# A change to a kernel

A Trainium2 kernel in raw Bass. Each change is traced through the code before it is run; then its result is given, and at the end why.

## The inputs

From the reference program:

~~~python
D_MODEL = 1024
BATCH = 1
SEQ = 128
DEPTH = 2
DEC_BATCH = 1
DEC_SEQ = 256
PAST_LEN = 128
GRID_W = 64
N_HEAD_A = 4
HD_A = 64
DV_A = 2 * HD_A
WIDTH_A = N_HEAD_A * DV_A
N_HEAD_B = 4
DK_B = 128
DV_B = 128
WIDTH_B = N_HEAD_B * DV_B
N_HEAD_C = 8
N_KV_C = 2
HD_C = 64
WIDTH_C = N_HEAD_C * HD_C
N_BRANCH = 3
D_FF = 2816
CHUNK = 64
Q_BLOCK = 128
ROPE_THETA = 10000.0
EPS = 1e-6
COL_SIZES = (
    N_HEAD_A * 2 * HD_A, N_HEAD_A * 2 * HD_A, WIDTH_A,
    N_HEAD_B * DK_B, WIDTH_B, N_HEAD_B * DK_B, N_HEAD_B * DK_B, WIDTH_B,
    WIDTH_C, N_KV_C * HD_C, N_KV_C * HD_C,
    N_BRANCH * D_MODEL,
)
COL_SPLITS = tuple(int(s) for s in np.cumsum(COL_SIZES)[:-1])
D_IN = int(sum(COL_SIZES))
kernel_name = 'hybrid_diffusion_prefix_trunk_step'
_drawn_inputs = setup_inputs
def setup_inputs(seed: int = 0) -> dict:
    key = jax.random.key(seed)
    ks = jax.random.split(key, 32)
    nrm = jax.random.normal
    f32 = jnp.float32
    d = D_MODEL
    return {
        'x_prompt': nrm(ks[0], (BATCH, SEQ, d), f32),
        'x_sample': nrm(ks[1], (DEC_BATCH, DEC_SEQ, d), f32),
        'c': nrm(ks[2], (DEC_BATCH, d), f32),
        'cache_a_k': nrm(ks[3], (DEC_BATCH, DEPTH, PAST_LEN, N_HEAD_A, 2 * HD_A), f32),
        'cache_a_v': nrm(ks[4], (DEC_BATCH, DEPTH, PAST_LEN, N_HEAD_A, DV_A), f32),
        'state_hgrn': nrm(ks[5], (DEC_BATCH, DEPTH, 2, N_HEAD_B, DK_B, DV_B), f32),
        'cache_c_k': nrm(ks[6], (DEC_BATCH, DEPTH, PAST_LEN, N_KV_C, HD_C), f32),
        'cache_c_v': nrm(ks[7], (DEC_BATCH, DEPTH, PAST_LEN, N_KV_C, HD_C), f32),
        'c_ctx': nrm(ks[8], (d,), f32),
        'ada_w': nrm(ks[9], (DEPTH, d, 9 * d), f32) * d ** -0.5,
        'ada_b': 0.02 * nrm(ks[10], (DEPTH, 9 * d), f32),
        'norm_pre': 1.0 + 0.05 * nrm(ks[11], (DEPTH, 3, d), f32),
        'norm_post': 1.0 + 0.05 * nrm(ks[12], (DEPTH, 3, d), f32),
        'ffn_gate': nrm(ks[13], (DEPTH, 2, d, D_FF), f32) * d ** -0.5,
        'ffn_up': nrm(ks[14], (DEPTH, 2, d, D_FF), f32) * d ** -0.5,
        'ffn_down': nrm(ks[15], (DEPTH, 2, D_FF, d), f32) * D_FF ** -0.5,
        'w_in': nrm(ks[16], (DEPTH, d, D_IN), f32) * d ** -0.5,
        'diff_lambda': 0.1 * nrm(ks[17], (DEPTH, 4, HD_A), f32),
        'diff_subln': 1.0 + 0.05 * nrm(ks[18], (DEPTH, DV_A), f32),
        'hgrn_lb': 0.5 * nrm(ks[19], (2, DEPTH, N_HEAD_B * DK_B), f32),
        'hgrn_gnorm': 1.0 + 0.05 * nrm(ks[20], (DEPTH, DV_B), f32),
        'gqa_qnorm': 1.0 + 0.05 * nrm(ks[21], (DEPTH, HD_C), f32),
        'gqa_knorm': 1.0 + 0.05 * nrm(ks[22], (DEPTH, HD_C), f32),
        'w_branch_a': nrm(ks[23], (DEPTH, WIDTH_A, d), f32) * WIDTH_A ** -0.5,
        'w_branch_b': nrm(ks[24], (DEPTH, WIDTH_B, d), f32) * WIDTH_B ** -0.5,
        'w_branch_c': nrm(ks[25], (DEPTH, WIDTH_C, d), f32) * WIDTH_C ** -0.5,
        'w_out': nrm(ks[26], (DEPTH, d, d), f32) * d ** -0.5,
    }
def setup_inputs(seed=0):
    import zlib
    import numpy as np
    out = dict(_drawn_inputs(seed))
    spreads = {}
    factors = {'state_hgrn': 8.0, 'gqa_qnorm': 8.0}
    for name, (base, spread) in spreads.items():
        noise = np.random.default_rng([zlib.crc32(name.encode()), seed]).standard_normal(out[name].shape)
        drawn = base * np.exp(spread * noise) if base else spread * noise
        out[name] = __import__('jax').numpy.asarray(drawn.astype(out[name].dtype))
    for name, factor in factors.items():
        out[name] = (out[name] * factor).astype(out[name].dtype)
    return out
~~~

## The kernel

This version passes the check below. Parts that the changes do not touch are left out, as marked.

~~~python
from collections import namedtuple
from contextlib import ExitStack
import math
import numpy as np
import concourse.bass as bass
from concourse import mybir
D, SEQ, LAT, DEPTH, PAST = 1024, 128, 256, 2, 128
T = SEQ + LAT
NB = T // 128
KT = D // 128
FF = 2816
FT = FF // 128
# ... lines 13 to 20 left out
AQ, AK, AV, BQ, BI, BFF, BFB, BG, CQ, CK, CV = 0, 4, 8, 12, 16, 20, 24, 28, 32, 36, 37
P_TILES = 38
# ... lines 23 to 28 left out
class Seen:
# ... lines 30 to 33 left out
    def next(self, key, count=1):
        self.n[key] = self.n.get(key, 0) + count
        return self.n[key]
    def value(self, key, back=0):
        return self.n.get(key, 0) - back
def build(nc, io, out):
    f32, f32r, u8 = mybir.dt.float32, mybir.dt.float32r, mybir.dt.uint8
    ALU, ACT, AX = mybir.AluOpType, mybir.ActivationFunctionType, mybir.AxisListType
    MUL, ADD, SUB = ALU.mult, ALU.add, ALU.subtract
    ds = bass.ds
    base = 16512
    def at(name, shape, dt, offset):
        size = (int(np.prod(shape[1:])) * (1 if dt == u8 else 4) + 31) // 32 * 32
        return nc.alloc_sbuf_tensor_at(name, shape, dt, offset=offset), offset + size
# ... lines 48 to 54 left out
    R = o
# ... lines 56 to 58 left out
    proj, r = at("proj", [128, P_TILES, T], f32, R)
# ... lines 60 to 71 left out
    gates = in_proj("gates", AQ, 4, f32)
    gate_b = in_proj("gate_b", AK, 8, f32)
# ... lines 74 to 77 left out
    mg = [[(in_proj("mg_hi0", AQ, 4, f32r), in_proj("mg_lo0", BI, 4, f32r)),
           (in_proj("mg_hi1", CQ, 4, f32r), at("mg_lo1", [128, 4, T], f32r, S_IN)[0])][m // 4] for m in range(KT)]
    def acc(m):
        return acc_e[:, m, :] if m < 6 else acc_c[:, m - 6, :]
    Y = R_END
    y, o = at("y", [128, KT, T], f32, Y)
# ... lines 84 to 90 stand in the diff
    assert o <= Y_END
    rows, o = at("rows", [128, 3, 128], f32, Y)
    x_rows, o = at("x_rows", [128, NB, D], f32, o)
    first_w, o = at("first_w", [128, 16, 1024], f32, R)
# ... lines 95 to 166 left out
    mG, o = at("mG", [128, KT, 2], f32, o)
# ... lines 168 to 177 left out
    nmax, o = at("nmax", [128, 2, 2], f32, o)
    esum, o = at("esum", [128, 2, 2], f32, o)
    rsum, o = at("rsum", [128, 2], f32, o)
    ends, o = at("ends", [128, 2, HB * NB], f32, o)
# ... lines 182 to 188 stand in the diff
    r_q, o = at("r_q", [128, NB], f32, o)
    r_t, o = at("r_t", [128, NB], f32, o)
    assert o <= nc.sbuf_usable_end, (o, nc.sbuf_usable_end)
    ident, ones = con[:, C_ID:C_ID + 128], con[:, C_ONE:C_ONE + 128]
    head_ones, swap = con[:, C_HEAD:C_HEAD + 128], con[:, C_SWAP:C_SWAP + 128]
    with ExitStack() as ctx:
        def pb(name, shape):
            return ctx.enter_context(nc.psum_tensor(name, shape, f32))
        X = [pb("X0", [128, 2, 512]), pb("X1", [128, 2, 512])]
        Ab = pb("Ab", [128, 512])
        S5, S6, S7 = pb("S5", [128, 512]), pb("S6", [128, 512]), pb("S7", [128, 512])
        G = [Ab, S7, S5, S6]
        MOD = [Ab, S7]
        SPREAD = (S6[:, 0:T], S5[:, 0:T])
# ... lines 203 to 205 left out
        hi_ready = [sem(f"hi_ready{s}") for s in range(SPLIT)]
        lo_ready = [sem(f"lo_ready{s}") for s in range(SPLIT)]
        unit_done = [sem(f"unit_done{s}") for s in range(SPLIT)]
# ... lines 209 to 216 stand in the diff
                 "c_sq_ready c_sum_ready c_raw_ready c_root_ready a_ln_ready c_norm_done dup_ready dup_copied "
                 "rec_gate_ready f_ready logf_ready diag_in lev_free dec_ready exp_ready lev_ready lev_prod lev_taken "
                 "st_in st_exp q_dec_ready k_dec_ready kn_ready kn_copied st_ready st_taken o_ready o_taken bg_ready "
                 "sig_ready acc_ready mg_ready y_turned y_out_ready rows_out_ready tok_ready tok_root stored_a stored_c stored_s stored_y s_in_s ctx_c_in v_ready c_keys_ready").split()
        S = {n: sem(n) for n in names}
# ... lines 222 to 227 left out
        def weight(w, L, r0, nk, col, width, f=None):
# ... lines 229 to 231 left out
        def halves(L, w, col, dest, rhs, tag, tiles=KT, f=None):
            return [Unit("w", min(4, tiles - k0), 256, weight(io[w], L, k0 * 128, min(4, tiles - k0), col, 256, f), dest, k0,
# ... lines 234 to 242 left out
        def between(units, riders, first=0, rest=0):
            out_, n, r = units[:first], len(units) - first - rest, len(riders) // 2
            for j, u in enumerate(units[first:]):
# ... lines 246 to 248 left out
        def beside(units, riders, first=0, rest=0):
# ... lines 250 to 287 left out
        PHASES, W = {"first": ada(0, 1, 2) + ada(0, 0, 1)}, []
        for L in range(DEPTH):
# ... lines 290 to 303 left out
        ALL, TILE_OF, tiles = [], {}, 0
        BANK, TURN, turns = [], [], [0] * 4
        ALL = []
        for name, units in PHASES.items():
# ... lines 308 to 325 left out
        ALL = [(name, j) for name, j in ALL if name != "first"]
        PLACE = [*range(14), *range(18, 22)]
        READERS, BEHIND = {}, {}
        for name, units in PHASES.items():
# ... lines 330 to 332 left out
            last = [u for u in PHASES[L, ("up0", "fill", "up1")[n]] if u.kind == "w"][-1]
            y_units = [u for u in PHASES[L, ("down0", "out", "down1")[n]] if u.kind == "w"]
            if n == 1:
                READERS[name] = [last] * 9 + [y_units[1]] * 9
                behind = [last.n + 4 + j for j in range(9)] + [last.n + 14 + j // 3 for j in range(9)]
            else:
                READERS[name] = [last] * 11 + [y_units[18 + i] for i in (1, 1, 1, 1, 2, 2, 3)]
                behind = [last.n + 8 + j for j in range(11)]
# ... lines 341 to 360 left out
        ALL, RING = order, []
# ... lines 362 to 390 left out
        def _(sp):
            seen = Seen()
            def stream(n0, n1):
                for u in ALL[n0:n1]:
                    if u.raw >= RAW:
                        reader = READERS[u.raw_turn][u.raw - RAW]
                        sp.wait_ge(unit_done[reader.split], reader.split_turn + 1)
                    elif u.raw_turn:
                        before = RING[u.raw_turn * RAW + u.raw - RAW]
                        if before.kind == "w":
                            sp.wait_ge(lo_ready[before.split], before.split_turn + 1)
                        else:
                            sp.wait_ge(S["ada_used"], before.n + 1)
                    sp.dma_start(raw_of(u).rearrange("p (k c) -> p k c", c=u.width), u.src).then_inc(loaded[u.raw], 16)
# ... lines 405 to 426 left out
        def _(pool):
            seen = Seen()
            def lows(upto):
                for u in W[seen.value("low"):min(upto, len(W))]:
# ... lines 431 to 433 left out
                    for part in (slice(0, half), slice(half, 2 * half)):
                        ins = nc.gpsimd.tensor_tensor(slot(w_lo, u)[:, part], raw_of(u)[:, part], slot(w_hi, u)[:, part], SUB)
# ... lines 436 to 439 left out
            def rec_decays():
                pool.wait_ge(S["diag_in"], seen.next("diag_in"))
                for n, (l, half) in enumerate(ITEMS):
                    par, b = LEVELS[l], LEVELS[l] // 2
                    for d in range(2 if l else 0):
                        src = (b_f, b_b)[d][:, half * 768:half * 768 + 768].rearrange("p (n c) -> p n c", c=par)
                        dst = dec[d][:, :].rearrange("p (n c) -> p n c", c=par)
# ... lines 447 to 466 left out
        def _(pe):
# ... lines 468 to 492 left out
            def fill(count):
                for u in PHASES[L, "fill"][seen.next("fill", count) - count - 58 * L:][:count]:
                    if u.tag in (("ya", 0), ("yc", 0)):
                        pe.wait_ge(S["split_ready"], 3 * L + 1 + (u.tag[0] == "yc"))
                    gemm(u)
            def evicted(tag, m):
                for g in (TILE_OF[L, tag, m] - 1, TILE_OF[L, tag, m]):
                    pe.wait_ge(g_free[BANK[g]], TURN[g] + 1)
            def ada_unit(u):
                if u.raw < 0:
                    pe.wait_ge(loaded[RAW + u.n], 16)
                else:
                    pe.wait_ge(loaded[u.raw], 16 * (u.raw_turn + 1 + (RAW <= u.raw < RAW + 16)))
                g = u.n // KT
                if u.first and g >= 2:
                    pe.wait_ge(S["ada_copied"], g - 1)
                w = raw_of(u).rearrange("p (t q c) -> p q t c", q=4, c=32)
                for q in range(4):
                    mm = nc.tensor.matmul(MOD[g % 2][32 * q:32 * q + 32, 0:256].rearrange("p (t c) -> p t c", c=32),
                                          c_col[:, u.k0, :], w[:, q, :, :], start=u.first, stop=u.last, tile_position=(0, 32 * q))
                mm.then_inc(S["ada_used"], 1)
                if u.last:
                    seen.next("group")
            def stream(units, moving=None):
                units = list(units)
                if callable(moving):
                    head = [u for u in units if u.kind == "w"][:4]
                    moving(head)
                    units = [u for u in units if u not in head]
                    moving = None
                n = 0
                for u in units:
                    if u.kind == "ada":
                        ada_unit(u)
                        continue
                    if moving and n < len(moving) - 1:
                        pe.wait_ge(S[moving[0]], moving[1 + n])
                    n += 1
                    pe.wait_ge(lo_ready[u.split], u.split_turn + 1)
                    if u.first:
                        pe.wait_ge(x_free[u.dest], seen.next(("xf", u.dest)))
                    for m in range(2):
                        mm = product(X[u.dest][:, m, 0:T], u, m, u.k0, u.first, u.last)
                        if m == 0 and u.last and u.tag == ("y", 3):
                            mm.then_inc(S["half_done"], 1)
                    mm.then_inc(unit_done[u.split], 1)
            def by_tiles(head):
                def part(u, k):
                    if k % 4 == 0:
                        pe.wait_ge(lo_ready[u.split], u.split_turn + 1)
                        if u.first:
                            pe.wait_ge(x_free[u.dest], seen.next(("xf", u.dest)))
                    for m in range(2):
                        mm = product(X[u.dest][:, m, 0:T], u, m, u.k0, k == 0, k == KT - 1, (k % 4,))
                    if k % 4 == 3:
                        mm.then_inc(unit_done[u.split], 1)
                for k in range(4):
                    pe.wait_ge(S["h_ready"], seen.next("h_ready"))
                    part(head[0], k)
                    part(head[1], k)
                for k in range(4, KT):
                    pe.wait_ge(S["h_ready"], seen.next("h_ready"))
                    part(head[2], k)
                for k in range(4, KT):
                    part(head[3], k)
            def tokens(rows):
                return [rows[:, b * 128:b * 128 + 128] for b in range(NB)]
            def token_sums(dst, rows, start, stop):
                for b, r in enumerate(tokens(rows)):
                    mm = nc.tensor.matmul(dst[:, 0:NB], r, pick[:, NB - 1 - b:2 * NB - 1 - b], start=start and b == 0,
                                          stop=stop and b == NB - 1)
                return mm
            def spread(dst, col):
                for b in range(NB):
                    mm = nc.tensor.transpose(dst[:, b * 128:b * 128 + 128], col[:, b:b + 1].broadcast_to([128, 128]), ident)
# ... lines 568 to 594 stand in the diff
                for k in range(KT):
                    pe.wait_ge(S["x_sq_ready"], seen.next("x_sq_ready"))
                    mm = token_sums(S5, sq[:, k, :], k == 0, k == KT - 1)
                    if k % 2 and k // 2 < len(units):
                        ada_unit(units[k // 2])
                mm.then_inc(S["sum_ready"], 1)
                pe.wait_ge(S["r_ready"], seen.next("r_ready"))
                spread(SPREAD[0], r_t)
            def c_sum(t):
# ... lines 604 to 607 left out
                nc.tensor.matmul(S6[:, 0:T], head_ones, c_sq[:, t, :], start=True, stop=True).then_inc(S["c_sum_ready"], 1)
            def a_sums(h0):
                if h0:
                    pe.wait_ge(S["a_ln_ready"], 2 * L + 1)
                for h, d in ((h0, X[1][:, 1, 0:T]), (h0 + 1, S6[:, 0:T])):
# ... lines 613 to 746 left out
            def pairs_of_act():
                last = seen.next("act_ready", 11)
# ... lines 749 to 850 left out
        def _(act):
            seen = Seen()
            A = nc.scalar.activation
            def highs(upto):
                for u in W[seen.value("high"):min(upto, len(W))]:
# ... lines 856 to 859 left out
                    A(slot(w_hi, u), raw_of(u), ACT.Copy).then_inc(hi_ready[u.split], 1)
            def stream(units, output, behind=None):
                for u in units:
                    if u.kind == "w":
                        ends = output and u.last and u.tag[0] in ("gate", "y")
                        if ends:
                            output(u)
                        if u.tag != ("y", 3) or not u.last:
                            highs(u.n + SPLIT + 1)
                        if ends and behind:
                            behind(u)
# ... lines 871 to 880 left out
            def gate_out(u):
# ... lines 882 to 885 left out
                if kind == "ga" and m >= 4 or kind == "gc" and m < 4:
                    before = TILE_OF[L, "ya", (m + 4) % 8]
                    act.wait_ge(g_free[BANK[before]], TURN[before] + 1)
                if kind == "gc" and m >= 4:
                    act.wait_ge(S["gate_free"], 8 * L + m - 3)
                dst, m4 = (gate_b, m) if kind == "gb" else (gates, m % 4)
                A(dst[:, m4, :], G[BANK[g]][:, 0:T], ACT.Copy).then_inc(g_free[BANK[g]], 1)
                if m % 4 == 3:
                    act.wait_ge(g_free[BANK[g]], TURN[g] + 1)
                    four = dst[:, m4 - 3:m4 + 1, :]
                    A(four, four, ACT.Sigmoid).then_inc(S["gate_ready"], 1)
            def evicted(tag, m):
                for g in (TILE_OF[L, tag, m] - 1, TILE_OF[L, tag, m]):
                    act.wait_ge(g_free[BANK[g]], TURN[g] + 1)
            def inverse_root(parts, scale, dst, src):
                for out_, sums in parts:
                    ins = A(out_, sums, ACT.Ln, bias=eps[:, 0:1], scale=scale)
                ins.then_inc(S["act_step"], 1)
                act.wait_ge(S["act_step"], seen.next("act_step"))
                return A(dst, src, ACT.Exp, scale=-0.5)
            def root_of_sums(sums):
                A(r_q[:, :], sums, ACT.Sqrt, bias=eps[:, 0:1], scale=1.0 / D).then_inc(S["root_ready"], 1)
            def gap(units, upto):
                highs(upto)
                act.wait_ge(S["x_sum_made"], seen.next("x_sum_made"))
                root_of_sums(x_sum[:, :])
                act.wait_ge(S["ada_used"], units[:9][-1].n + 1)
# ... lines 913 to 917 left out
            def x_squares(k0, k1):
                for k in range(k0, k1):
                    act.wait_ge(S["x_ready"], seen.next("x_ready"))
                    A(sq[:, k, :], x[:, k, :], ACT.Square).then_inc(S["x_sq_ready"], 1)
            def h_highs(k0, k1):
                for k in range(k0, k1):
                    act.wait_ge(S["norm_ready"], seen.next("norm_ready"))
                    for g, (t0, t1) in enumerate(((0, SEQ), (SEQ, T))):
                        ins = A(h_hi[:, k, t0:t1], sq[:, k, t0:t1], ACT.Identity, bias=mB[:, k, g:g + 1])
                    ins.then_inc(S["hh_ready"], 1)
            def gate_silu(u):
                act.wait_ge(unit_done[u.split], u.split_turn + 1)
                act.wait_ge(S["act_ready"], seen.next("act_ready"))
# ... lines 931 to 939 stand in the diff
                    ins.then_inc(S["g_made"], 1)
                    seen.next("g_made")
# ... lines 942 to 948 stand in the diff
                        act.wait_ge(unit_done[u.split], u.split_turn + 1)
                        if i == 0:
                            act.wait_ge(S["mg_factor_made"], seen.next("mg_factor_made"))
# ... lines 952 to 955 left out
                    act.wait_ge(S["half_done"], halves_done)
                    squared(u, 6)
                    gated(u, 6)
                    gated_squared(6)
# ... lines 960 to 968 stand in the diff
                        for k in (2 * u.tag[1], 2 * u.tag[1] + 1):
                            gated_squared(k)
                return go, behind
# ... lines 972 to 975 left out
            def norm_of_c(n):
                if n == 2:
                    act.wait_ge(S["nat_copied"], seen.value("nat_copied"))
# ... lines 979 to 982 left out
                if n == 3:
                    evicted("p", CK)
                    A(c_sq[:, :, :], proj[:, CQ:CQ + 5, :], ACT.Square).then_inc(S["c_sq_ready"], 1)
# ... lines 986 to 989 left out
            def gates_of_b(n):
                if n in (0, 3):
                    z, bd = ((BFF, b_f), (BFB, b_b))[n // 3]
                    evicted("p", z + 3)
                    zz = proj[:, z:z + 4, :].rearrange("p h t -> p (h t)")
# ... lines 995 to 1000 left out
                if n == 8:
                    evicted("p", BG + 3)
                    A(proj[:, BQ:BQ + 4, :], proj[:, BQ:BQ + 4, :], ACT.Silu)
                    A(proj[:, BG:BG + 4, :], proj[:, BG:BG + 4, :], ACT.Silu).then_inc(S["bg_ready"], 1)
            def attention(kind):
# ... lines 1006 to 1012 left out
                def copy(n):
# ... lines 1014 to 1018 left out
                    A(pT[:, 0:cs, 0:w], X[n % 2][:, 0:cs, 0:w], ACT.Copy).then_inc(S["turned_copied"], 1)
# ... lines 1020 to 1034 left out
            def mixer(L):
# ... lines 1036 to 1055 left out
                A(c_kd[:, :, :], X[1][:, :, :], ACT.Copy).then_inc(S["dup_copied"], 1)
                fill(1)
                act.wait_ge(S["br_ready"], seen.next("br_ready"))
                A(br[0][0][:, :, :], proj[:, AQ:AQ + 4, :], ACT.Copy).then_inc(S["br_hi_ready"], 1)
# ... lines 1060 to 1068 left out
                A(br[2][0][:, :, :], proj[:, CQ:CQ + 4, :], ACT.Copy).then_inc(S["br_hi_ready"], 1)
                fill(PRELUDE)
                def decays(n):
                    if n == 0:
                        act.wait_ge(S["diag_in"], seen.next("diag_in"))
                    for d in range(2):
                        if n == 1:
                            act.wait_ge(S["lev_ready"], 28 * L + 1 + d)
                        if n < 2:
                            for j in range(6):
                                t0 = (6 * n + j) * 128
                                src, to = (b_f, b_b)[d][:, t0:t0 + 128], dec[d][:, j * 128:j * 128 + 128]
                                A(to[:, 0:64], src[:, 0:64], ACT.Exp, bias=(b_f, b_b)[d][:, t0 + 63 + d:t0 + 64 + d], scale=-1.0)
                                ins = A(to[:, 64:], src[:, 64:], ACT.Exp, bias=neg_mid[:, d, 6 * n + j:6 * n + j + 1])
                            ins.then_inc(S["exp_ready"], 1)
# ... lines 1084 to 1116 left out
                A(o_sq[:, :, :], proj[:, BQ:BQ + 4, :], ACT.Square).then_inc(S["o_sq_ready"], 1)
                fill(2)
                head_roots()
                act.wait_ge(S["br_ready"], seen.next("br_ready"))
                act.wait_ge(S["stored_s"], seen.next("stored_s", 32))
                A(br[1][0][:, :, :], proj[:, BQ:BQ + 4, :], ACT.Copy).then_inc(S["br_hi_ready"], 1)
# ... lines 1123 to 1130 stand in the diff
            A(c_col[:, :, 0:2].rearrange("p k g -> p g k"), misc[:, 0:16].rearrange("p (g k) -> p g k", g=2), ACT.Silu) \
                .then_inc(S["c_ready"], 1)
            A(lb[:, 1, :, :], lb_d[:, :, :], ACT.Sigmoid)
            A(omlb[:, 1, :, :], lb_d[:, :, :], ACT.Sigmoid, scale=-1.0)
            root_table()
            x_squares(0, KT)
            act.wait_ge(S["sum_ready"], seen.next("sum_ready"))
            root_of_sums(S5[:, 0:NB])
# ... lines 1139 to 1143 left out
            for L in range(DEPTH):
                stream(PHASES[L, "up0"], gate_silu)
# ... lines 1146 to 1149 left out
                stream(PHASES[L, "down0"], *y_squares(15 * L + 1, True))
                gap(PHASES[L, "gap0"], END[L, "down0"] + SPLIT)
                mixer_loads(L)
                stream(PHASES[L, "proj"], None)
                mixer(L)
                root_table()
                stream(PHASES[L, "out"], *y_squares(15 * L + 14, True))
                gap(PHASES[L, "gap1"], END[L, "out"] + SPLIT)
                silu_table()
                stream(PHASES[L, "up1"], gate_silu)
# ... lines 1160 to 1176 left out
        def _(dve):
# ... lines 1178 to 1182 left out
            def step(ins):
                ins.then_inc(S["dve_step"], 1)
                dve.wait_ge(S["dve_step"], seen.next("dve_step"))
            def wide(v, n):
                return v.unsqueeze(1).broadcast_to([128, n, v.shape[-1]])
            def ada_take(u):
                g = u.n // KT
                dve.wait_ge(S["ada_used"], u.n + 1)
                V.transpose(ada_t[:, :], MOD[g % 2][:, 0:256]).then_inc(S["ada_copied"], 1)
                dve.wait_ge(S["ada_copied"], g + 1)
# ... lines 1193 to 1199 stand in the diff
                            ada_take(u)
                        continue
                    if u.last and u.tag[0] in outputs:
                        if u.tag == ("y", 3):
                            dve.wait_ge(S["half_done"], seen.next("half_done"))
# ... lines 1205 to 1211 stand in the diff
                    dve.wait_ge(S["half_done"], seen.next("half_done"))
                else:
                    dve.wait_ge(unit_done[u.split], u.split_turn + 1)
            def fill(count):
                for u in PHASES[L, "fill"][seen.next("fill", count) - count - 58 * L:][:count]:
                    kind, i = u.tag
                    if kind == "p":
                        tile_wait(u, 0)
                        V.tensor_scalar(proj[:, i, :], G[BANK[u.dest]][:, 0:T], 1.0, None, MUL).then_inc(g_free[BANK[u.dest]], 1)
                    if kind in ("ya", "yc"):
                        if i % 2 == 0:
                            dve.wait_ge(S["gate_ready"], 6 * L + i // 2 + 1 + 2 * (kind == "yc"))
                        for m in range(2):
                            t, g = 2 * i + m, u.dest + m
                            tile_wait(u, m)
                            if kind == "ya":
# ... lines 1228 to 1251 stand in the diff
            def low_rows(b, t0):
                dve.wait_ge(S["br_hi_ready"], seen.next("br_hi_ready"))
                V.tensor_tensor(br[b][1][:, :, :], proj[:, t0:t0 + 4, :], br[b][0][:, :, :], SUB).then_inc(S["split_ready"], 1)
            def layer_vec(L, r0):
                return vec[:, L, r0:r0 + KT].unsqueeze(2).broadcast_to([128, KT, 2])
            def shifts(L, n):
                dve.wait_ge(S["mod_taken"], MOD_READY[L, 3 * n])
                m0 = 3 * n * KT
                step(V.tensor_tensor(mB[:, :, :], mod[:, m0:m0 + KT, :], layer_vec(L, m0), ADD))
            def scales(L, n):
                dve.wait_ge(S["mod_taken"], MOD_READY[L, 3 * n + 1])
                m0 = (3 * n + 1) * KT
                step(V.tensor_tensor(mA[:, :, :], mod[:, m0:m0 + KT, :], layer_vec(L, m0), ADD))
                step(V.tensor_scalar(mA[:, :, :], mA[:, :, :], 1.0, None, ADD))
                step(V.tensor_tensor(mA[:, :, :], mA[:, :, :], layer_vec(L, V_PRE + n * KT), MUL))
            def marked(ins):
                ins.then_inc(S["dve_step"], 1)
                return seen.next("dve_step")
            GROUPS = list(enumerate(((0, SEQ), (SEQ, T))))
            def inverse_root():
                dve.wait_ge(S["root_ready"], seen.next("root_ready"))
                V.reciprocal(r_t[:, :], r_q[:, :]).then_inc(S["r_ready"], 1)
                dve.wait_ge(S["r_ready"], seen.next("r_ready"))
            def first_pre():
                inverse_root()
                V.tensor_copy(x_sum[:, :], S5[:, 0:NB])
                first = [u for u in PHASES["first"] if u.last]
                ada_take(first[0])
                scales(0, 0)
                dve.wait_ge(S["spread_ready"], seen.next("spread_ready"))
                for k in range(KT):
                    for g, (t0, t1) in GROUPS:
                        ins = V.scalar_tensor_tensor(sq[:, k, t0:t1], x[:, k, t0:t1], mA[:, k, g:g + 1], SPREAD[0][:, t0:t1], MUL, MUL)
                made = marked(ins)
                ada_take(first[1])
                dve.wait_ge(S["dve_step"], made)
                shifts(0, 0)
                dve.sem_inc(S["norm_ready"], KT)
                dve.wait_ge(S["norm_ready"], seen.next("my_norm", KT))
                for k in range(KT):
                    low(k)
            def low(k):
                dve.wait_ge(S["hh_ready"], seen.next("hh_ready"))
                for g, (t0, t1) in GROUPS:
                    ins = V.scalar_tensor_tensor(h_lo[:, k, t0:t1], sq[:, k, t0:t1], mB[:, k, g:g + 1],
                                                 h_hi[:, k, t0:t1], ADD, SUB)
                ins.then_inc(S["h_ready"], 1)
            def post_factors(L, n):
                dve.wait_ge(S["mod_taken"], MOD_READY[L, 3 * n + 2])
# ... lines 1301 to 1305 left out
                dve.sem_inc(S["mg_factor_made"], 1)
            def joint(units):
# ... lines 1308 to 1311 left out
                dve.wait_ge(S["spread_ready"], seen.next("spread_ready"))
                add_to_x(0)
                dve.wait_ge(S["cross_ready"], seen.next("cross_ready"))
# ... lines 1315 to 1318 left out
                V.tensor_tensor(x_sum[:, :], x_sum[:, :], grown[:, :], ADD).then_inc(S["x_sum_made"], 1)
# ... lines 1320 to 1323 left out
                dve.wait_ge(S["spread_ready"], seen.next("spread_ready"))
                dve.wait_ge(S["ada_used"], units[2].n + 1)
                for k in range(KT):
                    for g, (t0, t1) in GROUPS:
                        ins = V.scalar_tensor_tensor(sq[:, k, t0:t1], x[:, k, t0:t1], mA[:, k, g:g + 1], SPREAD[1][:, t0:t1], MUL, MUL)
                    ins.then_inc(S["norm_ready"], 1)
# ... lines 1330 to 1335 left out
                    dve.wait_ge(S["norm_ready"], seen.next("my_norm"))
                low(KT - 1)
            def last_post():
                dve.wait_ge(S["root_ready"], seen.next("root_ready"))
                step(V.reciprocal(r_tok[:, :], r_q[:, :]))
                dve.sem_inc(S["tok_root"], 1)
                dve.wait_ge(S["spread_ready"], seen.next("spread_ready"))
                for c in range(4):
                    t = slice(2 * c, 2 * c + 2)
                    step(V.tensor_tensor(x[:, t, :], x[:, t, :], wide(SPREAD[0], 2), MUL))
                    if c < 3:
                        V.tensor_tensor(x[:, t, :], x[:, t, :], y[:, t, :], ADD).then_inc(S["x_ready"], 2)
                    else:
                        for k in (2 * c, 2 * c + 1):
                            V.tensor_tensor(x[:, k, :], x[:, k, :], y[:, k, :], ADD).then_inc(S["x_ready"], 1)
            def up_out(u, i):
                dve.wait_ge(x_free[0], seen.next(("mine", 0)))
                V.tensor_tensor(prod[:, 0:2, :], X[1][:, :, 0:T], silu[:, :, :], MUL).then_inc(x_free[1], 1)
                dve.wait_ge(x_free[1], seen.next(("mine", 1)))
                step(V.tensor_scalar(act_hi[:, ds(i * 2, 2), :], prod[:, 0:2, :], 1.0, None, MUL))
# ... lines 1356 to 1393 stand in the diff
            def proj_out():
                def go(u, i):
                    V.tensor_scalar(proj[:, ds(i * 2, 2), :], X[u.dest][:, :, 0:T], 64 ** -0.5 if 2 * i < AK else 1.0, None, MUL) \
                        .then_inc(x_free[u.dest], 1)
                    dve.wait_ge(x_free[u.dest], seen.next(("mine", u.dest)))
                    dve.sem_inc(S["proj_ready"], 1)
                return go
            def rope(tile0, tiles, xb):
# ... lines 1402 to 1406 left out
                v = proj[:, tile0:tile0 + tiles, SEQ:T]
                dve.wait_ge(S["swap_ready"], seen.next("swap_ready"))
                V.tensor_tensor(tt, s, wide(con[:, C_SIN:C_SIN + LAT], tiles), MUL)
                step(V.tensor_tensor(uu, v, wide(con[:, C_COS:C_COS + LAT], tiles), MUL))
                V.tensor_tensor(v, tt, uu, ADD).then_inc(S["rope_done"], 1)
                dve.wait_ge(S["rope_done"], seen.next("my_rope"))
            def attention(kind):
# ... lines 1414 to 1432 left out
                def take(n):
# ... lines 1434 to 1436 left out
                    if kind == "a":
                        V.tensor_copy(proj[:, AQ + h, t], S5[:, 0:128]).then_inc(S["out_taken"], 1)
                    else:
                        V.tensor_copy(proj[0:64, CQ + h, t], S5[0:64, 0:128])
                        V.tensor_copy(proj[64:128, CQ + h, t], S6[64:128, 0:128]).then_inc(S["out_taken"], 1)
# ... lines 1442 to 1477 left out
            def gates_of_b(n):
                if n in (1, 2, 4, 5):
# ... lines 1480 to 1483 left out
                    for h in (0, 1) if n in (1, 4) else (2, 3):
                        V.tensor_scalar(bd[:, h * T:h * T + T], bd[:, h * T:h * T + T], lbl[:, 1, d, h:h + 1],
                                        lbl[:, 0, d, h:h + 1], MUL, ADD)
                        ins = V.tensor_scalar(proj[:, z + h, :], proj[:, z + h, :], lbl[:, 1, d, h:h + 1], None, MUL)
# ... lines 1488 to 1490 left out
                if n in (6, 7, 8, 9):
                    src, dst = ((b_f, b_f), (b_b, scan_b))[n // 8]
                    if n in (6, 8):
                        dve.wait_ge(S["logf_ready"], seen.next("logf_ready"))
                    for h in (0, 1) if n in (6, 8) else (2, 3):
                        ins = V.tensor_tensor_scan(dst[:, h * T:h * T + T], reset[:, :], src[:, h * T:h * T + T], 0.0, MUL, ADD)
# ... lines 1497 to 1503 left out
            def recurrence():
# ... lines 1505 to 1557 left out
                for h in range(HB):
                    ins = V.tensor_tensor(ks4[:, h], e4[:, 0, h, 0:2].unsqueeze(2).broadcast_to([128, 2, 128]), bf4[:, h, 0:2, :], SUB)
                ins.then_inc(S["st_exp"], 1)
                for h in range(HB):
                    ins = V.tensor_tensor(qs4[:, h], e4[:, 1, h, 1:3].unsqueeze(2).broadcast_to([128, 2, 128]), bb4[:, h, 1:3, :], SUB)
# ... lines 1563 to 1567 left out
                for d in range(2):
# ... lines 1569 to 1571 left out
                    if d == 0:
                        dve.wait_ge(S["exp_ready"], seen.next("exp_ready", 2))
                        pb4 = proj[:, BFB:BFB + 4, :].rearrange("p h (b t) -> p h b t", b=NB)
                        for h in range(HB):
                            ins = V.tensor_tensor(ks4[:, h], ks4[:, h], pb4[:, h, 0:3:2, :], MUL)
# ... lines 1577 to 1601 left out
            def mixer(L):
# ... lines 1603 to 1625 left out
                for g in range(KVC):
# ... lines 1627 to 1631 left out
                    ins = V.tensor_copy(c_vd[:, g, 3, :, :], wide(ctx_cv[:, g * 64:g * 64 + 64], 2))
                ins.then_inc(S["v_ready"], 1)
# ... lines 1634 to 1641 left out
            for name in (x_free[0], x_free[1], S["act_ready"]):
                dve.sem_inc(name, 1)
# ... lines 1644 to 1655 left out
            V.tensor_tensor(lb_d[:, :, :], m_lb[:, :, 1, :], m_lb[:, :, 0, :], SUB).then_inc(S["vec_ready"], 1)
            V.tensor_tensor(sub_g[:, :], misc[:, M_SUB:M_SUB + DEPTH], con[:, C_LAM + DEPTH:C_LAM + 2 * DEPTH], MUL)
            V.tensor_scalar(qn_g[:, :], misc[:, M_QN:M_QN + DEPTH], 64 ** -0.5, None, MUL)
            for b in range(NB):
# ... lines 1660 to 1663 left out
                else:
                    V.tensor_copy(xb[:, 0], S7[:, :].rearrange("p (k t) -> p k t", k=4))
                    V.tensor_copy(xb[:, 1], S5[:, :].rearrange("p (k t) -> p k t", k=4)).then_inc(S["x_ready"], KT)
            def layer_lambda():
# ... lines 1668 to 1670 left out
                V.tensor_reduce(lam_s[:, :, :].rearrange("p l a -> p (l a)"), lam_p[:, :, :], AX.X, ADD) \
                    .then_inc(S["lam_ready"], 1)
            def factors(L, n):
                def early():
                    if (L, n) != (DEPTH - 1, 2):
                        shifts(L + n // 2, (n + 1) % 3)
                        scales(L + n // 2, (n + 1) % 3)
                return early
            def take_groups(units):
                for u in units:
                    if u.last:
                        ada_take(u)
            for L in range(DEPTH):
# ... lines 1684 to 1691 left out
                stream(PHASES[L, "up0"], {"up": up_out})
                post_factors(L, 0)
                stream(PHASES[L, "down0"], {"y": y_out(True)}, factors(L, 0))
                joint(PHASES[L, "gap0"])
                take_groups(PHASES[L, "gap0"][KT:])
                if L == 0:
                    dve.wait_ge(S["c_ready"], 2)
# ... lines 1699 to 1708 stand in the diff
                post_factors(L, 2)
                stream(PHASES[L, "down1"], {"y": y_out(L + 1 < DEPTH)}, factors(L, 2))
                if L + 1 == DEPTH:
                    last_post()
# ... lines 1713 to 1772 left out
~~~

## The check

Each version is built for the chip and then run in the instruction-level simulator with its race detector on. The run must end, and the outputs must be finite and agree with the reference within bounds. A version can fail by a data race, a semaphore race, a deadlock, NaN or inf, wrong values, a read of memory that it has not written, or a refusal by the build. The simulator fills memory that was never written with NaN and refuses most reads of bytes that still belong to an earlier tile.

## Change 1, to the kernel above

~~~diff
--- before.py
+++ after.py
@@ -84,7 +84,8 @@
     sq, o = at("sq", [128, KT, T], f32, o)
     hold_sq, _ = at("hold_sq", [128, 3, 1024], f32, o - KT * T * 4)
     silu, o = at("silu", [128, 2, T], f32, o)
-    prod, o = at("prod", [128, 4, T], f32, o)
+    prod, o = at("prod", [128, 2, T], f32, o)
+    y_sum, o = at("y_sum", [128, T], f32, o)
     Y_END = Y + 36864
     ada_t, o = at("ada_t", [128, 256], f32, o)
     part, o = at("part", [128, T], f32, o)
@@ -182,7 +183,6 @@
     neg_mid, o = at("neg_mid", [128, 2, HB * NB], f32, o)
     r_tok, o = at("r_tok", [128, NB], f32, o)
     dend, o = at("dend", [128, 2, HB], f32, o)
-    y_sum, o = at("y_sum", [128, T], f32, o)
     x_sum, o = at("x_sum", [128, NB], f32, o)
     grown, o = at("grown", [128, NB], f32, o)
     pick, o = at("pick", [128, 2 * NB - 1], f32, o)
@@ -209,8 +209,8 @@
         x_free = [sem("x0_free"), sem("x1_free")]
         g_free = [sem(f"g{b}_free") for b in range(4)]
         names = ("const_in table_in mask_in rows_in lam_in_s lam_ready x_in xs_in rows_turned vec_ready c_ready c_zero x_turned x_copied x_ready "
-                 "x_sq_ready y_sq_ready g_made c_made y_added parts_ready x_sum_made cross_ready mg_factor_made spread_ready r_ready sum_ready root_ready norm_ready hh_ready h_ready silu_ready act_ready "
-                 "dve_step act_step half_done gate_ready gate_free sum_made mg_hi_ready ada_used ada_copied mod_taken "
+                 "x_sq_ready y_sq_ready g_made c_made y_added c_added parts_ready x_sum_made cross_ready mg_factor_made spread_ready r_ready sum_ready root_ready norm_ready hh_ready h_ready silu_ready act_ready "
+                 "dve_step act_step half_done gate_ready gate_free gated_made mg_hi_ready ada_used ada_copied mod_taken "
                  "proj_ready ctx_in nat_ready nat_copied nat_out swap_ready rope_done scores_ready max_ready "
                  "probs_ready comb_ready turned_ready turned_copied out_ready out_taken "
                  "o_sq_ready o_sum_ready o_root_ready br_ready br_hi_ready split_ready "
@@ -568,27 +568,28 @@
                 mm.then_inc(S["spread_ready"], 1)
             def y_sums():
                 pe.wait_ge(S["y_sq_ready"], seen.next("y_sq_ready", KT))
-                token_sums(S5, prod[:, 2, :], True, False)
+                token_sums(S5, prod[:, 0, :], True, False)
                 pe.wait_ge(S["parts_ready"], seen.next("parts_ready"))
                 token_sums(S5, silu[:, 0, :], False, True).then_inc(S["sum_ready"], 1)
             def gap(units):
-                ada_unit(units[0])
+                for u in units[:2]:
+                    ada_unit(u)
                 y_sums()
                 pe.wait_ge(x_free[0], seen.value(("xf", 0)) + 1)
                 token_sums(X[0][:, 0, 0:NB], y_sum, True, False)
-                ada_unit(units[1])
+                ada_unit(units[2])
                 pe.wait_ge(S["r_ready"], seen.next("r_ready"))
                 spread(SPREAD[0], r_t)
                 token_sums(X[0][:, 1, 0:NB], silu[:, 1, :], True, False)
                 pe.wait_ge(S["parts_ready"], seen.next("parts_ready"))
                 token_sums(X[0][:, 0, 0:NB], part, False, True)
                 pe.wait_ge(S["c_made"], seen.next("c_made", KT))
-                token_sums(X[0][:, 1, 0:NB], prod[:, 3, :], False, True).then_inc(S["cross_ready"], 1)
-                for u in units[2:6]:
+                token_sums(X[0][:, 1, 0:NB], prod[:, 1, :], False, True).then_inc(S["cross_ready"], 1)
+                for u in units[3:7]:
                     ada_unit(u)
                 pe.wait_ge(S["r_ready"], seen.next("r_ready"))
                 spread(SPREAD[1], r_t)
-                for u in units[6:]:
+                for u in units[7:]:
                     ada_unit(u)
                 return by_tiles
             def x_sums(units):
@@ -931,9 +932,10 @@
                 A(silu[:, :, :], X[0][:, :, 0:T], ACT.Silu).then_inc(x_free[0], 1)
             def y_squares(halves_done, cross):
                 def squared(u, k):
-                    if k >= 3:
-                        act.wait_ge(S["y_added"], seen.next("y_added"))
-                    A(prod[:, k % 2 * 2, :] if k else silu[:, 0, :], X[u.dest][:, k % 2, 0:T], ACT.Square).then_inc(S["y_sq_ready"], 1)
+                    if 2 <= k < 7:
+                        act.wait_ge(S["y_added"], 6 * seen.value("y_phases") + k - 1)
+                    dst = silu[:, 0, :] if k == 0 else prod[:, 0, :] if k == 7 else S5[:, 0:T]
+                    A(dst, X[u.dest][:, k % 2, 0:T], ACT.Square).then_inc(S["y_sq_ready"], 1)
                 def gated(u, k):
                     for g, (t0, t1) in enumerate(((0, SEQ), (SEQ, T))):
                         ins = A(y[:, k, t0:t1], X[u.dest][:, k % 2, t0:t1], ACT.Identity, scale=mG[:, k, g:g + 1])
@@ -942,7 +944,10 @@
                 def gated_squared(k):
                     if cross:
                         act.wait_ge(S["g_made"], KT * seen.value("y_phases") + k + 1)
-                        A(prod[:, k % 2 * 2 + 1, :] if k else silu[:, 1, :], y[:, k, :], ACT.Square).then_inc(S["c_made"], 1)
+                        if 2 <= k < 7:
+                            act.wait_ge(S["c_added"], 6 * seen.value("y_phases") + k - 1)
+                        dst = silu[:, 1, :] if k == 0 else prod[:, 1, :] if k == 7 else S6[:, 0:T]
+                        A(dst, y[:, k, :], ACT.Square).then_inc(S["c_made"], 1)
                 def go(u):
                     i = u.tag[1]
                     if i < 3:
@@ -960,9 +965,9 @@
                     act.wait_ge(unit_done[u.split], u.split_turn + 1)
                     squared(u, 7)
                     gated(u, 7)
+                    gated_squared(7)
                     act.wait_ge(S["sum_ready"], seen.next("sum_ready"))
                     root_of_sums(S5[:, 0:NB])
-                    gated_squared(7)
                     seen.next("y_phases")
                 def behind(u):
                     if u.tag[1] < 3:
@@ -1123,8 +1128,8 @@
                 fill(3)
                 for u in PHASES[L, "merge"]:
                     for m in (2 * u.tag[1], 2 * u.tag[1] + 1):
-                        act.wait_ge(S["sum_made"], 8 * L + m + 1)
-                        A(mg[m][0][:, m % 4, :], gate_b[:, m, :], ACT.Copy).then_inc(S["mg_hi_ready"], 1)
+                        act.wait_ge(S["gated_made"], 16 * L + 2 * m + 2)
+                        A(mg[m][0][:, m % 4, :], G[BANK[u.dest + m % 2]][:, 0:T], ACT.Copy).then_inc(S["mg_hi_ready"], 1)
                     highs(u.n + SPLIT + 1)
             act.wait_ge(S["vec_ready"], 1)
             act.wait_ge(S["c_zero"], 1)
@@ -1193,7 +1198,7 @@
                 V.tensor_copy(mod[:, KT * u.tag:KT * u.tag + KT, :], ada_t[:, :].rearrange("p (t c) -> p t c", c=32)[:, :, 0:2]) \
                     .then_inc(S["mod_taken"], 1)
                 dve.wait_ge(S["mod_taken"], g + 1)
-            def stream(units, outputs, early=None, behind=3):
+            def stream(units, outputs, early=None, behind=("y", 3)):
                 for u in units:
                     if u.kind == "ada":
                         if u.last:
@@ -1205,7 +1210,7 @@
                         else:
                             dve.wait_ge(unit_done[u.split], u.split_turn + 1)
                         outputs[u.tag[0]](u, u.tag[1])
-                    if early and u.first and u.tag == ("y", behind):
+                    if early and u.first and u.tag == behind:
                         early()
             def tile_wait(u, m):
                 if m == 0 and u.width == 256:
@@ -1228,24 +1233,30 @@
                                 V.tensor_tensor(acc(t), G[BANK[g]][:, 0:T], gates[:, t % 4, :], MUL) \
                                     .then_inc(g_free[BANK[g]], 1)
                             else:
-                                V.tensor_tensor(gates[:, t % 4, :], G[BANK[g]][:, 0:T], gates[:, t % 4, :], MUL) \
-                                    .then_inc(g_free[BANK[g]], 1)
-                                dve.wait_ge(g_free[BANK[g]], TURN[g] + 1)
-                                V.tensor_tensor(acc(t), acc(t), gates[:, t % 4, :], ADD).then_inc(S["gate_free"], 1)
+                                V.tensor_tensor(G[BANK[g]][:, 0:T], G[BANK[g]][:, 0:T], gates[:, t % 4, :], MUL) \
+                                    .then_inc(S["gate_free"], 1)
+                                dve.wait_ge(S["gate_free"], 8 * L + t + 1)
+                                V.tensor_tensor(acc(t), G[BANK[g]][:, 0:T], acc(t), ADD).then_inc(g_free[BANK[g]], 1)
             def merge():
                 def low(t):
                     dve.wait_ge(S["mg_hi_ready"], 8 * L + t + 1)
-                    V.tensor_tensor(mg[t][1][:, t % 4, :], gate_b[:, t, :], mg[t][0][:, t % 4, :], SUB).then_inc(S["mg_ready"], 1)
+                    g = TILE_OF[L, "yb", t]
+                    V.tensor_tensor(mg[t][1][:, t % 4, :], G[BANK[g]][:, 0:T], mg[t][0][:, t % 4, :], SUB) \
+                        .then_inc(g_free[BANK[g]], 1)
+                    if t % 4 == 3:
+                        dve.wait_ge(g_free[BANK[g]], TURN[g] + 1)
+                        dve.sem_inc(S["mg_ready"], 4)
                 dve.wait_ge(S["gate_ready"], 6 * L + 6)
-                dve.wait_ge(S["gate_free"], 8 * L + 8)
+                last = TILE_OF[L, "yc", KT - 1]
+                dve.wait_ge(g_free[BANK[last]], TURN[last] + 1)
                 for u in PHASES[L, "merge"]:
                     for m in range(2):
                         t, g = 2 * u.tag[1] + m, u.dest + m
                         tile_wait(u, m)
-                        V.tensor_tensor(gate_b[:, t, :], G[BANK[g]][:, 0:T], gate_b[:, t, :], MUL) \
-                            .then_inc(g_free[BANK[g]], 1)
-                        dve.wait_ge(g_free[BANK[g]], TURN[g] + 1)
-                        V.tensor_tensor(gate_b[:, t, :], gate_b[:, t, :], acc(t), ADD).then_inc(S["sum_made"], 1)
+                        V.tensor_tensor(G[BANK[g]][:, 0:T], G[BANK[g]][:, 0:T], gate_b[:, t, :], MUL) \
+                            .then_inc(S["gated_made"], 1)
+                        dve.wait_ge(S["gated_made"], 16 * L + 2 * t + 1)
+                        V.tensor_tensor(G[BANK[g]][:, 0:T], G[BANK[g]][:, 0:T], acc(t), ADD).then_inc(S["gated_made"], 1)
                         if t:
                             low(t - 1)
                 low(KT - 1)
@@ -1356,38 +1367,49 @@
                 V.tensor_tensor(act_lo[:, ds(i * 2, 2), :], prod[:, 0:2, :], act_hi[:, ds(i * 2, 2), :], SUB) \
                     .then_inc(S["act_ready"], 1)
             def y_out(cross):
-                def with_x(k):
+                def with_x(u, k):
                     dve.wait_ge(S["g_made"], KT * seen.value("y_phases") + k + 1)
                     if not cross:
                         return
-                    if k == 0:
-                        V.tensor_tensor(y_sum[:, :], x[:, k, :], y[:, k, :], MUL)
-                    elif k < KT - 1:
-                        step(V.tensor_tensor(part[:, :], x[:, k, :], y[:, k, :], MUL))
+                    dst = part if k else y_sum
+                    for g, (t0, t1) in GROUPS:
+                        ins = V.scalar_tensor_tensor(dst[:, t0:t1], X[u.dest][:, k % 2, t0:t1], mG[:, k, g:g + 1], x[:, k, t0:t1],
+                                                     MUL, MUL)
+                    if k == KT - 1:
+                        ins.then_inc(S["parts_ready"], 1)
+                        return
+                    step(ins)
+                    if k:
                         step(V.tensor_tensor(y_sum[:, :], y_sum[:, :], part[:, :], ADD))
-                    else:
-                        V.tensor_tensor(part[:, :], x[:, k, :], y[:, k, :], MUL).then_inc(S["parts_ready"], 1)
-                def added(k):
-                    dve.wait_ge(S["c_made" if cross else "y_sq_ready"], KT * seen.value("y_phases") + k + 1)
+                def square_added(k):
+                    dve.wait_ge(S["y_sq_ready"], KT * seen.value("y_phases") + k + 1)
                     if k:
-                        n, at_ = 2 if cross else 1, k % 2 * 2
-                        step(V.tensor_tensor(silu[:, 0:n, :], silu[:, 0:n, :], prod[:, at_:at_ + n, :], ADD))
-                        dve.sem_inc(S["parts_ready" if k == 6 else "y_added"], 1)
+                        V.tensor_tensor(silu[:, 0, :], S5[:, 0:T], silu[:, 0, :], ADD).then_inc(S["y_added"], 1)
+                        dve.wait_ge(S["y_added"], seen.next("y_added"))
+                def gated_square_added(k):
+                    if not cross:
+                        return
+                    dve.wait_ge(S["c_made"], KT * seen.value("y_phases") + k + 1)
+                    if k:
+                        V.tensor_tensor(silu[:, 1, :], S6[:, 0:T], silu[:, 1, :], ADD).then_inc(S["c_added"], 1)
+                        dve.wait_ge(S["c_added"], seen.next("c_added"))
                 def freed(u):
-                    dve.wait_ge(S["g_made"], KT * seen.value("y_phases") + 2 * u.tag[1] + 2)
                     dve.sem_inc(x_free[u.dest], 1)
                     seen.next(("mine", u.dest))
                 def go(u, i):
                     if i < 3:
+                        for k in (2 * i, 2 * i + 1):
+                            square_added(k)
+                            with_x(u, k)
                         freed(u)
                         for k in (2 * i, 2 * i + 1):
-                            with_x(k)
-                        for k in (2 * i, 2 * i + 1):
-                            added(k)
+                            gated_square_added(k)
                         return
-                    with_x(6)
-                    added(6)
-                    with_x(7)
+                    square_added(6)
+                    with_x(u, 6)
+                    gated_square_added(6)
+                    dve.sem_inc(S["parts_ready"], 1)
+                    with_x(u, 7)
                     freed(u)
                     seen.next("y_phases")
                 return go
@@ -1699,10 +1721,10 @@
                     step(V.tensor_tensor(neg_lam[:, :], lam_s[:, :, 1], lam_s[:, :, 0], SUB))
                     step(V.tensor_tensor(neg_lam[:, :], neg_lam[:, :], con[:, C_LAM:C_LAM + DEPTH], SUB))
                 layer_factors(L)
-                stream(PHASES[L, "proj"], {"proj": proj_out()})
+                stream(PHASES[L, "proj"], {"proj": proj_out()}, factors(L, 1), ("proj", 5))
                 mixer(L)
                 post_factors(L, 1)
-                stream(PHASES[L, "out"], {"y": y_out(True)}, factors(L, 1), 0)
+                stream(PHASES[L, "out"], {"y": y_out(True)})
                 joint(PHASES[L, "gap1"])
                 take_groups(PHASES[L, "gap1"][KT:])
                 stream(PHASES[L, "up1"], {"up": up_out})
~~~

### Trace

1. The hunks, in order.
- Allocation: `prod` shrinks from 4 to 2 rows; `y_sum` moves from the tail into the Y region.
- Names: `c_added` is new, and `gated_made` replaces `sum_made`.
- PE `y_sums`/`gap`: reads move to `prod[:, 0, :]` and `prod[:, 1, :]`; ada units are regrouped 2/1/4/rest.
- ACT `squared`: k 1..6 go to bank S5, k=7 to `prod[:, 0]`, with waits on `y_added`.
- ACT `gated_squared`: k 1..6 go to bank S6, k=7 to `prod[:, 1]`, with waits on `c_added`. `gated_squared(7)` moves before the `sum_ready` wait.
- ACT merge: `mg` hi is read from bank G.
- DVE `stream`: `behind` becomes a whole tag.
- DVE `fill`/`merge`: products and sums stay in place in PSUM; `g_free` and `mg_ready` move.
- DVE `y_out`: `with_x` reads X with `mG`; the square sums split in two.
- Driver: `factors(L, 1)` moves from "out" to ("proj", 5).

2. Space. Four rows of `prod` become two plus one row of `y_sum`, so the Y region shrinks by 384*4 = 1536 bytes and the tail loses another 1536. Both limits only loosen. `up_out` uses `prod[:, 0:2, :]`, which still fits. `y_sum` is written at k=0 of each crossing phase before any read of it. This closes.

3. Operand legality. The Trainium skill allows a VectorE instruction one PSUM tensor input, and fp32 writes into PSUM. `V.tensor_tensor(silu[:, 0, :], S5[:, 0:T], silu[:, 0, :], ADD)` has one. The in-place `G[BANK[g]]` products pair a bank with `gates`, `acc(t)` or `gate_b`, all SBUF. `low` pairs a bank with `mg[t][0]`. `with_x` has X in PSUM, with `mG` and `x` in SBUF. ACT reads X and writes S5 in fp32. None touches PSUM from GpSimd. All are legal.

4. Merge by hand, L=0. At t=0 DVE multiplies and `gated_made` reaches 1. It waits for 1, then adds, reaching 2. ACT at m=0 waits for 16*0+0+2 = 2 and reads that bank. At t=1 the counts are 3 and 4, then `low(0)` waits `mg_hi_ready` 1 and frees the bank of tile 0. At t=7 the counts are 15 and 16, and ACT waits 16. Can PE stall for a bank? Tile t-1 is freed after tile t, so at most two tiles are held of four banks. `mg_ready` rises by 4 after t=3 and t=7, behind a `g_free` wait; a wait for any value 1..8 is still met. The moving wait values are left out, but a later increment only delays them.

5. `fill` for "yc". `gate_free` now counts the product that reads `gates`, which is what `gate_out` protects with `8 * L + m - 3`. `g_free` follows the `acc` addition. `merge` now waits for `g_free` of the last yc tile, which covers both the `gates` reads and `acc`. This closes.

6. S5 inside a y phase, first phase (`y_phases` 0). `squared(1)` writes S5 and `y_sq_ready` reaches 2. DVE `square_added(1)` waits 0+1+1 = 2, reads S5, and `y_added` becomes 1. `squared(2)` waits 6*0+2-1 = 1. Middle: `squared(4)` waits 3, which means the k=3 read is done. `squared(6)` waits 5, the k=5 read. Six `y_added` increments per phase match the factor 6. ACT against DVE is ordered on S5.

7. S6 likewise. `gated_squared(2)` waits `c_added` 1 and `gated_squared(6)` waits 5. The next PE write is `spread(SPREAD[0], r_t)` into S6, after `r_ready`. That is incremented by the reciprocal in `inverse_root`, which DVE issues after `gated_square_added(6)`, and that function waits for its own `c_added`. The S6 reads are complete first.

8. Who writes S5 next after the k=6 read? PE, in `y_sums`: `pe.wait_ge(S["y_sq_ready"], seen.next("y_sq_ready", KT))` and then `token_sums(S5, prod[:, 0, :], True, False)`, which writes columns 0:3. The `parts_ready` wait comes only after this first group of matmuls. Does `y_sq_ready` = 8 imply that DVE has read S5 for k=6?

9. The eighth increment is from `squared(u, 7)`. Its guard is `if 2 <= k < 7:`, so k=7 waits on no `y_added`. The waits before it on ACT in the last unit are `half_done`, `y_added` 5 in `squared(6)`, `g_made` 7 (ACT's own) and `c_added` 5 in `gated_squared(6)`, then `unit_done`. The latest DVE event among them is `gated_square_added(5)`, in DVE's `go` for i=2. The S5 read of `square_added(6)` comes after that, in the last `go`, and sets `y_added` to 6. No ACT instruction before `squared(7)` waits for 6.

10. Could PE itself be ordered another way? `gap` first runs two ada units. These wait on `loaded`, and on a first unit `ada_copied` at `g - 1`, which concerns an earlier group's transpose on DVE. The group placement in the phases is left out, but groups that ride in a y stream are taken as DVE passes them, before its last `go`. The `x_free[0]` wait comes after `y_sums`. `parts_ready`, which DVE raises after `square_added(6)`, would order it but is waited for after the first S5 write. So DVE's read `S5[:, 0:T]` for k=6 and PE's write to `S5[:, 0:3]` are unordered, in one bank.

11. In the old code the k=6 square lay in `prod[:, 0]` and PE's first `y_sums` matmul read `prod[:, 2]`, so S5 had no DVE reader then. The hazard is new. In time DVE has one short instruction to do, while ACT has two gates, a square and another square, so DVE is likely ahead; but that is timing, not an order. The Trainium skill says any two engines in one bank and quadrant must be semaphore-guarded, and that an overlap raises a collision.

12. `freed(u)` after `with_x(u, 7)`: `dve.sem_inc` is a sequencer increment, and the k=7 read of X is not waited for. Does the early `x_free` let PE overwrite X? The unit's dest is not printed. If it is 1, the next write of X[1] is after the second `parts_ready` wait, which the k=7 read raises. If it is 0, the first write goes to `X[0][:, 0]`, a different bank from `[:, 1]`; `X[0][:, 1]` is written after `r_ready`, from a later DVE instruction. No earlier fault than step 10 is shown.

13. `y_sum` in PE's `token_sums(X[0][:, 0, 0:NB], y_sum, True, False)`: `with_x(u, 6)` steps before `dve.sem_inc(S["parts_ready"], 1)`, and `y_sums` has waited for it. `silu[:, 1]` is final there too. `prod[:, 1]` waits `c_made` 8. These close.

14. `factors(L, 1)` at ("proj", 5) waits `MOD_READY[L, 6]` and `[L, 7]`, on `mod_taken`, which DVE itself raises. If those groups rode after that unit DVE would hang; the placement is left out, so it decides nothing. The values go to `mA`/`mB`, whose earlier ACT readers DVE has already awaited through `hh_ready`.

15. Weighing. Merge and gate paths hold. The fault is S5 reused as PE's sum bank with only `y_sq_ready` in front: no printed semaphore orders DVE's k=6 read before PE's first `token_sums(S5, ...)`. A detector of ordering would meet it in the first "down0"; values would likely be right. The forecast is a data race on S5, with residual doubt over the omitted lines.

Verdict before the run: it fails with a data race (chance of passing: 23 in 100).

### Result

The version failed with a data race.

~~~text
PsumBankConflict: PSUM bank conflict (core 0): PE WRITE(S5) and the earlier DVE READ(S5) both use PSUM bank 5, partitions 0-31, and nothing orders them: the earlier instruction is DVE instruction #136 and engine PE is only synchronized with DVE instructions through #129.
Prior Instruction I-19256 : DVE TensorTensor wait:S[y_sq_ready]>=7 out=[dt.float32@silu_110_set:[[768, 128], [1, 384]]] in=[dt.float32@S5_set:[[512, 128], [1, 384]], dt.float32@silu_110_set:[[768, 128], [1, 384]]] op=AluOpType.add  update:S[y_added]++1
Current Instruction I-4794 :  PE Matmult wait:S[y_sq_ready]>=8 out=[dt.float32@S5_set:[[512, 128], [1, 3]]] in=[dt.float32@pick_193_set+2:[[5, 128], [1, 3]], dt.float32@prod_111_set:[[768, 128], [1, 128]]] start_tensor_calc=True stop_tensor_calc=False tile_size=(128, 128) tile_position=(0, 0) 
~~~

## Trying a fix

Steps 8 to 10 found this: PE, released by `y_sq_ready` 8, writes `S5[:, 0:3]` while DVE #136, the k=6 add, may still read S5; PE is synchronized only through #129. `y_sums` needs its existing `parts_ready` wait before the first `token_sums`.

~~~diff
--- before.py
+++ after.py
@@ -569,6 +569,6 @@
             def y_sums():
                 pe.wait_ge(S["y_sq_ready"], seen.next("y_sq_ready", KT))
+                pe.wait_ge(S["parts_ready"], seen.next("parts_ready"))
                 token_sums(S5, prod[:, 0, :], True, False)
-                pe.wait_ge(S["parts_ready"], seen.next("parts_ready"))
                 token_sums(S5, silu[:, 0, :], False, True).then_inc(S["sum_ready"], 1)
             def gap(units):
~~~

DVE raises `parts_ready` only after `square_added(6)` has awaited its own `y_added`, so the S5 read precedes PE's write. The increment also comes without `cross`, and the counts stay unchanged. ACT reaches `gated_squared(6)` and `squared(7)` without needing `y_sums`, so no cycle appears. S6 is already guarded by `r_ready`. The remaining risk is a second fault in the left-out lines, such as the placement behind `factors(L, 1)` or the moved `y_sum`; a pass is more likely than not. Chance of passing: 69 in 100.

The patched version passed the check.

The run confirms that the early `parts_ready` wait orders DVE's last S5 read before PE's first write, and that no second fault shows in the check; the patched version was not run on a chip. The patch cures the fault. It gives up one overlap: PE's first sum group now also waits for `with_x(u, 6)` and `gated_square_added(6)`. The rest of the change stands.

## Why change 1 failed

The Trainium skill's PSUM page gives the rule: accesses of two engines to one bank and quadrant need a semaphore between them. Before the change the squares lay in SBUF, so DVE had no S5 read for PE to wait for in a y phase. On a chip an overlap would raise `PSUM_COLLISION` and could spoil the read; even without overlap, PE landing first would overwrite three columns.

The trace in hindsight. The forecast before the first run was right. Steps 8 to 10 decided it. Step 1 is wrong in one detail: in `fill` only the "yc" product stays in the bank, and the sum goes to `acc(t)`; only `merge` keeps both in PSUM. The verdict does not rest on it.

Step 10 rested on unseen group placement, and the message settles it. Steps 12 and 14 left the dest of the last unit and the placement of the ada groups open; the patched version keeps those lines, so its pass shows that neither brings a fault in the check.

To carry over. When intermediate results move into a PSUM bank that another engine later reuses, check that the reusing engine is ordered after every other engine's earlier access to the same bank and quadrant, the last read included, and not only after the write that produced the data.
